# A change to a kernel

A Trainium2 kernel in Tile. Each change is traced through the code before it is run; then its result is given, and at the end why.

## The inputs

From the reference program:

~~~python
D_MODEL = 1024
BATCH = 1
SEQ = 256
DEPTH = 2
CHUNK = 64
N_A_LAYERS = max(1, DEPTH // 2)
N_B_LAYERS = DEPTH - N_A_LAYERS
GLA_HEADS = 4
GLA_DK = D_MODEL // 2 // GLA_HEADS
GLA_DV = D_MODEL // GLA_HEADS
GLA_GATE_RANK = 16
GLA_GATE_TAU = 16.0
GLA_HK = GLA_HEADS * GLA_DK
GLA_HV = GLA_HEADS * GLA_DV
GLA_IN = 2 * GLA_HK + 2 * GLA_HV + GLA_GATE_RANK
DIFF_HEADS = 8
DIFF_DH = D_MODEL // (2 * DIFF_HEADS)
DIFF_DV = 2 * DIFF_DH
DIFF_QK = DIFF_HEADS * DIFF_DH
Q_BLOCK = 128
REL_BUCKETS = 32
REL_MAX_DIST = 128
MOE_GROUPS = 4
MOE_EXPERTS_PER_GROUP = 4
MOE_EXPERTS = MOE_GROUPS * MOE_EXPERTS_PER_GROUP
MOE_TOPK = 2
MOE_FF = D_MODEL // 2
DEEPNORM_ALPHA = (2.0 * DEPTH) ** 0.25
DEEPNORM_BETA = (8.0 * DEPTH) ** -0.25
LN_EPS = 1e-5
NEG_INF = -1e30
kernel_name = 'hybrid_gla_diffattn_hmoe_yoco'
_drawn_inputs = setup_inputs
def setup_inputs(seed: int = 0) -> dict:
    key = jax.random.key(seed)
    ks = jax.random.split(key, 24)
    def nrm(k, shape, scale):
        return jax.random.normal(k, shape, jnp.float32) * scale
    D = D_MODEL
    return {
        'x': nrm(ks[0], (BATCH, SEQ, D), 1.0),
        'a_w_in': nrm(ks[1], (N_A_LAYERS, D, GLA_IN), D ** -0.5),
        'a_w_gate2': nrm(ks[2], (N_A_LAYERS, GLA_GATE_RANK, GLA_HK), GLA_GATE_RANK ** -0.5),
        'a_b_gate': nrm(ks[3], (N_A_LAYERS, GLA_HK), 0.1),
        'a_g_norm': 1.0 + nrm(ks[4], (N_A_LAYERS, GLA_HV), 0.02),
        'a_w_out': nrm(ks[5], (N_A_LAYERS, GLA_HV, D), GLA_HV ** -0.5 * DEEPNORM_BETA),
        'kv_w': nrm(ks[6], (D, 2 * DIFF_QK + DIFF_HEADS * DIFF_DV), D ** -0.5),
        'b_w_q': nrm(ks[7], (N_B_LAYERS, D, 2 * DIFF_QK), D ** -0.5),
        'b_lam_q1': nrm(ks[8], (N_B_LAYERS, DIFF_DH), 0.1),
        'b_lam_k1': nrm(ks[9], (N_B_LAYERS, DIFF_DH), 0.1),
        'b_lam_q2': nrm(ks[10], (N_B_LAYERS, DIFF_DH), 0.1),
        'b_lam_k2': nrm(ks[11], (N_B_LAYERS, DIFF_DH), 0.1),
        'b_g_sub': 1.0 + nrm(ks[12], (N_B_LAYERS, DIFF_DV), 0.02),
        'b_w_out': nrm(ks[13], (N_B_LAYERS, DIFF_HEADS * DIFF_DV, D), (DIFF_HEADS * DIFF_DV) ** -0.5 * DEEPNORM_BETA),
        'rel_table': nrm(ks[14], (REL_BUCKETS, DIFF_HEADS), 0.2),
        'moe_w_group': nrm(ks[15], (DEPTH, D, MOE_GROUPS), D ** -0.5),
        'moe_b_group': nrm(ks[16], (DEPTH, MOE_GROUPS), 0.01),
        'moe_w_router': nrm(ks[17], (DEPTH, D, MOE_EXPERTS), D ** -0.5),
        'moe_b_router': nrm(ks[18], (DEPTH, MOE_GROUPS, MOE_EXPERTS_PER_GROUP), 0.01),
        'moe_w_gate': nrm(ks[19], (DEPTH, MOE_EXPERTS, D, MOE_FF), D ** -0.5),
        'moe_w_up': nrm(ks[20], (DEPTH, MOE_EXPERTS, D, MOE_FF), D ** -0.5),
        'moe_w_down': nrm(ks[21], (DEPTH, MOE_EXPERTS, MOE_FF, D), MOE_FF ** -0.5 * DEEPNORM_BETA),
        'ln_g': 1.0 + nrm(ks[22], (DEPTH, 2, D), 0.02),
        'ln_b': nrm(ks[23], (DEPTH, 2, D), 0.02),
    }
def setup_inputs(seed=0):
    import zlib
    import numpy as np
    out = dict(_drawn_inputs(seed))
    spreads = {}
    factors = {'a_b_gate': 4.601,
     'a_g_norm': 7.799,
     'b_lam_k1': 8.0,
     'b_lam_q2': 8.0,
     'b_g_sub': 8.0,
     'moe_b_group': 7.457,
     'moe_b_router': 7.872}
    for name, (base, spread) in spreads.items():
        noise = np.random.default_rng([zlib.crc32(name.encode()), seed]).standard_normal(out[name].shape)
        drawn = base * np.exp(spread * noise) if base else spread * noise
        out[name] = jnp.asarray(drawn.astype(out[name].dtype))
    for name, factor in factors.items():
        out[name] = (out[name] * factor).astype(out[name].dtype)
    return out
~~~

## The kernel

This version passes the check below. Parts that the changes do not touch are left out, as marked.

~~~python
import math
import numpy as np
import concourse.bass as bass
import concourse.tile as tile
from concourse import mybir
from concourse._compat import with_exitstack
F32 = mybir.dt.float32
F32R = mybir.dt.float32r
I32 = mybir.dt.int32
AF = mybir.ActivationFunctionType
ALU = mybir.AluOpType
AX = mybir.AxisListType
PSUM = bass.MemoryType.PSUM
DRAM = bass.MemoryType.DRAM
D = 1024
S = 256
KC = D // 128
E = 16
FF = 512
ALPHA = math.sqrt(2.0)
EPS = 1e-5
LAM0 = 0.8 - 0.6 * math.exp(-0.3)
RING = 16
OFF = 1000.0
EARLY = 3
C_AN, C_M1, C_IND, C_IO, C_S4, C_ONE, C_SUM, C_ID, C_U = 0, 128, 256, 258, 322, 342, 343, 344, 472
NCB = 344
P_G, P_B, P_GN, P_GS, P_WR = 0, 32, 64, 72, 73
NPB = 73 + 512
R_BR, R_LAM, R_BG = 0, 40, 296
@with_exitstack
def body(ctx, tc, x, w_in, wa_out, kv_w, wq, wb_out, wg, wu, wd, gate2, rows, rtab, lng, lnb, cblob, pblob, onehot, out):
    nc = tc.nc
    pe, act, dve, pool, sp = nc.tensor, nc.scalar, nc.vector, nc.gpsimd, nc.sync
    const = ctx.enter_context(tc.tile_pool(name="const", bufs=1))
    ringp = ctx.enter_context(tc.tile_pool(name="ring", bufs=RING))
    spare = ctx.enter_context(tc.tile_pool(name="spare", bufs=1))
    small = ctx.enter_context(tc.tile_pool(name="small", bufs=1))
    psum = ctx.enter_context(tc.tile_pool(name="psum", bufs=1, space=PSUM))
    dram = ctx.enter_context(tc.tile_pool(name="dram", bufs=1, space=DRAM))
    uid = [0]
    def nm(s):
        uid[0] += 1
        return f"{s}{uid[0]}"
    def pA():
        return psum.tile([128, 512], F32, tag="A", bufs=4, name=nm("pA"))
    def pB():
        return psum.tile([128, 512], F32, tag="B", bufs=2, name=nm("pB"))
    def pC():
        return psum.tile([128, 512], F32, tag="C", bufs=2, name=nm("pC"))
    def sm(shape, tag, dt=F32, bufs=2):
        return small.tile(shape, dt, tag=tag, bufs=bufs, name=nm(tag))
    act.preload_act_table_set("natural_log_exp_and_others")
    cb = const.tile([128, NCB], F32, name="cb")
    xa = const.tile([128, 2, D], F32, name="xa")
    for b in range(2):
        sp.dma_start(xa[:, b], x[0, b * 128:(b + 1) * 128])
    ident_r = const.tile([128, 128], F32R, name="ident_r")
    ident = ident_r.bitcast(F32)
    zero_r = const.tile([128, 1], F32R, name="zero_r")
    iota = cb[:, C_IO:C_IO + 64]
    pb = const.tile([128, NPB], F32, name="pb")
    rw = const.tile([1, R_LAM], F32, name="rw")
    lnr = const.tile([64, 256], F32R, name="lnr")
    sel_r = const.tile([64, 32], F32R, name="sel_r")
    ones_r = const.tile([128, 128], F32R, name="ones")
    ones = ones_r.bitcast(F32)
    cmp_ = const.tile([128, 10, 4, 4], F32, name="cmp")
    pool.memset(cmp_, 0.0)
    def newton(y, v, t):
        dve.tensor_mul(t, y, y)
        dve.scalar_tensor_tensor(t, t, -0.5, v, op0=ALU.mult, op1=ALU.mult)
        dve.scalar_tensor_tensor(y, t, 1.5, y, op0=ALU.add, op1=ALU.mult)
    def newton_rsqrt(v, shape, tag):
        y = sm(shape, tag + "y")
        t = sm(shape, tag + "t")
        dve.tensor_scalar(y.bitcast(I32), v.bitcast(I32), 1, None, op0=ALU.arith_shift_right)
        dve.tensor_scalar(y.bitcast(I32), y.bitcast(I32), -1, 0x5F3759DF, op0=ALU.mult, op1=ALU.add)
        for _ in range(3):
            newton(y, v, t)
        return y
    last_hi = [None]
    def split_w(pool_, t, k, scale=None):
        src = t[k // 4][:, k % 4]
        hi = pool_.tile([128, 512], F32R, tag="hi", bufs=3, name=nm("hi"))
        last_hi[0] = hi
        lo = pool_.tile([128, 512], F32R, tag="lo", bufs=2, name=nm("lo"))
        if scale is None:
            act.activation(hi, src, AF.Copy)
            dve.tensor_sub(lo, src, hi)
        else:
            act.activation(hi, src, AF.Copy, scale=scale)
            dve.scalar_tensor_tensor(lo, src, scale, hi, op0=ALU.mult, op1=ALU.subtract)
        return hi, lo
    def mm3(o, l, r, first, last, skip=False):
        pe.matmul(o, l[0], r[0], start=first, stop=False, skip_group_check=skip)
        pe.matmul(o, l[0], r[1], start=False, stop=False, skip_group_check=skip)
        pe.matmul(o, l[1], r[0], start=False, stop=last, skip_group_check=skip)
    def proj_tok(pool_, t, xs, evac=None, scale=None, side=iter(())):
        ps = [pA(), pA()]
        ws = []
        def block(b, k):
            tk = slice(b * 128, b * 128 + 128)
            mm3(ps[b], [a[:, tk] for a in xs(k)], ws[k], k == 0, k == KC - 1)
        for k in range(KC):
# ... lines 106 to 113 left out
        if evac:
            for b in range(2):
                evac(b, ps[b])
        return ps
    def proj_T(pool_, t, x_, evac):
        ps = [pA(), pA()]
        for k in range(KC):
            hi, lo = split_w(pool_, t, k)
            for c in range(4):
                w = slice(c * 128, c * 128 + 128)
                o = ps[c // 2][:, (c % 2) * 256:(c % 2) * 256 + 256]
                mm3(o, (hi[:, w], lo[:, w]), (x_[0][:, k], x_[1][:, k]), k == 0 and c % 2 == 0, k == KC - 1, True)
        for j in range(2):
            evac(j, ps[j])
    def transposes(src, evac, kps=range(4)):
        for kp in kps:
            p = pC()
            for kk in range(2):
                k = 2 * kp + kk
                for b in range(2):
                    pe.transpose(p[:, kk * 256 + b * 128:kk * 256 + b * 128 + 128], src[:, b, k * 128:(k + 1) * 128], ident)
            evac(kp, p)
    def split_T(hl):
        def ev(kp, p):
            pv = p.rearrange("p (k t) -> p k t", k=2)
            hi, lo = hl(kp)
            act.activation(hi, pv, AF.Copy)
            dve.tensor_sub(lo, pv, hi)
        return ev
    def bcast_row(r, tile_):
        p = tile_()
        for q in range(2):
            pe.matmul(p[:, q * 256:q * 256 + 256], sel_r[:, 2 * r + q:2 * r + q + 1].broadcast_to([64, 128]), lnr, start=True, stop=True)
        return p
    def add_branch(st, ps, b, h, junk):
        v = xa[:, b, h * 512:(h + 1) * 512]
        dve.scalar_tensor_tensor(v, v, 1.0, ps, op0=ALU.mult, op1=ALU.add, accum_out=st[0][:, b, h:h + 1])
        act.activation(junk(), v, AF.Square, accum_out=st[1][:, b, h:h + 1])
    def norm_stats():
        return sm([128, 2, 2], "lns"), sm([128, 2, 2], "lnq")
    def norm_mean(st):
        nd = sm([128, 2], "lnm")
        for b in range(2):
            dve.tensor_scalar(nd[:, b:b + 1], st[0][:, b, 0:1], st[0][:, b, 1:2], -1.0 / D, op0=ALU.add, op1=ALU.mult)
        return nd
    def norm_rstd(st, nd):
        a = sm([128, 2], "lna")
        dve.tensor_mul(a, nd, nd)
        dve.tensor_scalar(a, a, -EPS, None, op0=ALU.add)
        v = sm([128, 2], "lnv")
        for b in range(2):
            dve.tensor_scalar(v[:, b:b + 1], st[1][:, b, 0:1], st[1][:, b, 1:2], 1.0 / D, op0=ALU.add, op1=ALU.mult)
        dve.tensor_sub(v, v, a)
        y = sm([128, 2], "lny")
        act.activation(y, v, AF.Abs_reciprocal_sqrt)
        newton(y, v, a)
        return y
    def ring_slot():
        return ringp.tile([128, 2048], F32, tag="ring", name=nm("W"))
    def load_cols(parts, between=None):
        res = []
        for j in range(2):
            t = ring_slot().rearrange("p (k f) -> p k f", k=4)
            q = 2 if j == 0 and between else 4
            for k in range(0, 4, q):
                f = 0
                for w, c0, n in parts:
                    r = j * 512 + k * 128
                    sp.dma_start(t[:, k:k + q, f:f + n], w[r:r + q * 128, c0:c0 + n].rearrange("(k p) f -> p k f", p=128))
                    f += n
            res.append(t)
            if j == 0 and between:
                between()
        return res
    def load_moe(layer, res):
        n, spares = 0, []
        for e in range(E):
            gu, dn = [], []
            res.append((gu, dn))
            for j in range(6):
                if n == RING:
                    spares = yield
                if e == 8 and j == 0:
                    yield
                n += 1
                t = spares.pop(0) if spares else ring_slot()
                if j < 4:
                    t = t.rearrange("p (g k f) -> p g k f", g=2, k=2)
                    for gi, w in enumerate((wg, wu)):
                        sp.dma_start(t[:, gi], w[layer, e, j * 256:j * 256 + 256].rearrange("(k p) f -> p k f", p=128))
                    gu.append(t)
                else:
                    t = t.rearrange("p (k f) -> p k f", k=2)
                    sp.dma_start(t, wd[layer, e, (j - 4) * 256:(j - 4) * 256 + 256].rearrange("(k p) f -> p k f", p=128))
                    dn.append(t)
        yield
    def spare_tile(i, shape, dt, name):
        return spare.tile(shape, dt, tag=f"x{i}", bufs=1, name=name)
    M0, M1 = [], []
    mix0 = tc.tile_pool(name="mix0", bufs=1)
    mp = mix0.__enter__()
    id_f, u_f = (mp.tile([128, 128], F32, tag="state", bufs=3, name=nm("cf")) for _ in range(2))
    act.dma_start(id_f, cblob[:, C_ID:C_ID + 128])
    dve.tensor_copy(ident_r, id_f)
    dve.tensor_scalar(ones_r, id_f, 0.0, 1.0, op0=ALU.mult, op1=ALU.add)
    dve.tensor_scalar(zero_r, id_f[:, 0:1], 0.0, None, op0=ALU.mult)
    lrw = mp.tile([128, KC, 32], F32, tag="jk", name="lrw")
    pool.memset(lrw, 0.0)
    pool.memset(lrw[:, :, 17:18], 1.0)
    g2 = mp.tile([128, 512], F32, tag="g2", name="g2")
    dve.memset(g2, 0.0)
    def gate_loads():
        sp.dma_start(cb, cblob[:, 0:NCB])
        sp.dma_start(u_f, cblob[:, C_U:C_U + 128])
        sp.dma_start(lrw[:, :, 0:16], w_in[0, :, 3072:3088].rearrange("(k p) f -> p k f", p=128))
        for c in range(4):
            sp.dma_start(g2[32 * c:32 * c + 16], gate2[0])
        sp.dma_start(g2[16:17], rows[0:1, R_BG:R_BG + 512])
    head_cols = lambda h: [(w_in[0], h * 128, 128), (w_in[0], 512 + h * 128, 128), (w_in[0], 1024 + h * 256, 256)]
    u_r = const.tile([128, 128], F32R, name="u_r")
    W_h = [load_cols(head_cols(0), gate_loads)]
    tab = mp.tile([64, 1024], F32, tag="o", name="tab")
# ... lines 236 to 244 left out
    lamv = mp.tile([1, 256], F32, tag="lamv", name="lamv")
# ... lines 246 to 251 left out
    tvd = dram.tile([8, 384], F32, name="tvd")
# ... lines 253 to 266 left out
    def last_loads():
        late["m"].send([spare_tile(j, [128, 2048], F32, nm("W")) for j in range(2)])
        next(late["m"])
    wrg, rowb = [], []
    def constants():
        dve.tensor_add(sel_r, ident[0:64, 0:32], ident[0:64, 32:64])
        act.activation(u_r, u_f, AF.Copy)
        act.activation(lnr, lnf, AF.Copy)
        dve.tensor_sub(lnr[32:64], lnf[32:64], lnr[32:64])
        for layer in range(2):
            i = 2 * layer
            w = pb[:, P_WR + 256 * layer:P_WR + 256 * layer + 256].rearrange("p (k e) -> p k e", k=KC)
            t = const.tile([128, KC, 32], F32, name=f"wrg{layer}")
            pool.tensor_mul(t, w, pb[:, P_G + 8 * i:P_G + 8 * i + 8].unsqueeze(2).broadcast_to([128, KC, 32]))
            u = mp.tile([128, KC, 32], F32, tag="jk", name=nm("wb"))
            pool.tensor_mul(u, w, pb[:, P_B + 8 * i:P_B + 8 * i + 8].unsqueeze(2).broadcast_to([128, KC, 32]))
            r = sm([128, 2, 20], "rsum", bufs=1)
            for j, a in enumerate((t, u)):
                dve.tensor_reduce(r[:, j], a[:, :, 0:20].rearrange("p k e -> p e k"), op=ALU.add, axis=AX.X)
            p = pC()
            pe.matmul(p[:, 0:40], ones, r.rearrange("p j e -> p (j e)"), start=True, stop=True)
            pe.matmul(p[:, 20:40], ones[0:1, :], rw[:, R_BR + 20 * layer:R_BR + 20 * layer + 20], start=False, stop=True, skip_group_check=True)
            rb = const.tile([128, 2, 20], F32, name=f"rowb{layer}")
            dve.tensor_copy(rb, p[:, 0:40].rearrange("p (j e) -> p j e", j=2))
            wrg.append(t)
            rowb.append(rb)
        p = pB()
        pe.matmul(p[0:8, 0:384], rt, oh32, start=True, stop=True)
        tv = mp.tile([8, 384], F32, tag="g2", name="tv")
        dve.tensor_scalar(tv, p[0:8, 0:384], -1.0, None, op0=ALU.mult)
        pool.dma_start(tvd, tv)
        lp = mp.tile([1, 2, 64], F32, tag="lp", name="lp")
# ... lines 299 to 304 left out
        dve.tensor_scalar(ls[:, 3:4], ls[:, 2:3], -LAM0, None, op0=ALU.add)
        p = pB()
        pe.matmul(p[:, 0:1], ones[0:1, :], ls[:, 3:4], start=True, stop=True)
        nlam = sm([128, 1], "nlam", bufs=1)
        dve.tensor_copy(nlam, p[:, 0:1])
        gsub = sm([128, 1], "gsub", bufs=1)
        dve.tensor_scalar(gsub, pb[:, P_GS:P_GS + 1], 1.0 - LAM0, None, op0=ALU.mult)
        return nlam, gsub
    def residual(idx, scale):
        s = sm([128, 2, 2], "hsum2")
        for h in range(2):
            hs = slice(h * 512, h * 512 + 512)
            for i in range(2):
                p = bcast_row(8 * i + 2 * idx + h, pC)
                for b in range(2):
                    if i == 0:
                        dve.scalar_tensor_tensor(xa[:, b, hs], xa[:, b, hs], scale(b), p, op0=ALU.mult, op1=ALU.mult)
                    else:
                        dve.scalar_tensor_tensor(xa[:, b, hs], p, ALPHA, xa[:, b, hs], op0=ALU.mult, op1=ALU.add, accum_out=s[:, b, h:h + 1])
                    yield
        m = sm([128, 2], "piv")
        for b in range(2):
            dve.tensor_scalar(m[:, b:b + 1], s[:, b, 0:1], s[:, b, 1:2], -1.0 / D, op0=ALU.add, op1=ALU.mult)
            dve.tensor_scalar(xa[:, b], xa[:, b], m[:, b:b + 1], None, op0=ALU.add)
            yield
    def out_norm(mp, layer, slots, xs, scale, xtf):
        st = norm_stats()
        junk = lambda: mp.tile([128, 512], F32, tag="hi", bufs=3, name=nm("junk"))
        pl = pB()
        for h in range(2):
            ps = proj_tok(mp, slots[h], xs, scale=scale)
            if h == 1:
                act.activation(sm([128, 2], "warm"), last_hi[0][:, 0:2], AF.Abs_reciprocal_sqrt, scale=0.0, bias=1.0)
            for b in range(2):
                add_branch(st, ps[b], b, h, junk)
            for b in range(2):
                bs = slice(b * 128, b * 128 + 128)
                p = pC()
                for kk in range(4):
                    k = 4 * h + kk
                    pe.transpose(p[:, kk * 128:kk * 128 + 128], xa[:, b, k * 128:k * 128 + 128], ident)
                xt, src = xtf(h, b), p.rearrange("p (k t) -> p k t", k=4)
                if b == 0:
                    dve.tensor_copy(xt, src)
                else:
                    act.activation(xt, src, AF.Copy)
                for c in range(4):
                    pe.matmul(pl[32 * c:32 * c + 32, bs], wrg[layer][:, 4 * h + c], xt[:, c], start=h == 0 and b == 0, stop=h == 1, skip_group_check=True)
        nd = norm_mean(st)
        lt = mp.tile([128, S], F32, tag="hi", bufs=3, name=nm("lt"))
        dve.tensor_copy(lt, pl[:, 0:256])
        rstd = norm_rstd(st, nd)
        pl = pB()
        for b in range(2):
            pe.matmul(pl[:, b * 20:b * 20 + 20], lt[:, b * 128:b * 128 + 128], cb[:, C_S4:C_S4 + 20], start=True, stop=True)
        lg = sm([128, 10, 4], "lg")
        lgf = lg.rearrange("p g e -> p (g e)")
# ... lines 362 to 368 left out
    def moe(layer, M, lg, rstd, nd, side=None):
        with tc.tile_pool(name=f"moe{layer}", bufs=1) as mp:
            xg_tiles = {}
            xhi = mp.tile([128, 2, D], F32R, name="xhi")
            xlo = mp.tile([128, 2, D], F32R, name="xlo")
            def zero(p):
                pe.matmul(p, zero_r.broadcast_to([128, 128]), zero_r.broadcast_to([128, 512]), start=True, stop=False, skip_group_check=True)
# ... lines 376 to 395 left out
            dve.tensor_mul(sel, top, goh.unsqueeze(3).broadcast_to([128, 2, 4, 4]))
            pp = pC()
            sv = sel.rearrange("p b g e -> p b (g e)")
            pe.matmul(pp[:, 0:32], u_r, sel.rearrange("p b g e -> p (b g e)"), start=True, stop=True)
            pe.matmul(pp[:, 16:32], ones_r, sv[:, 0], start=False, stop=True, skip_group_check=True)
            pc = pB()
            pe.matmul(pc[0:1, 0:16], ones_r[:, 0:1], sv[:, 0], start=True, stop=False)
            pe.matmul(pc[0:1, 0:16], ones_r[:, 0:1], sv[:, 1], start=False, stop=True)
            cnt = sm([1, E + 1], "cnt", I32)
            dve.tensor_copy(cnt[:, 0:E], pc[0:1, 0:16])
# ... lines 406 to 408 left out
            OH = {}
            def one_hot(g):
                OH[g] = mp.tile([128, 2, 4, 64], F32R, tag="OH", bufs=2, name=nm("OH"))
                for b in range(2):
                    dve.tensor_tensor(OH[g][:, b],
                                      posm[:, b, 4 * g:4 * g + 4].unsqueeze(2).broadcast_to([128, 4, 64]),
                                      iota.unsqueeze(1).broadcast_to([128, 4, 64]), op=ALU.is_equal)
            gcol, bcol = P_G + 16 * layer, P_B + 16 * layer
            def gather(ohs, n, evac):
                per = min(512 // n, KC)
                for k in range(KC):
                    if k % per == 0:
                        p = pC()[:, 0:per * n].rearrange("p (k s) -> p k s", k=per)
                    q = 0
                    for b in range(2):
                        for xs in (xhi, xlo):
                            pe.matmul(p[:, k % per], xs[:, b, k * 128:(k + 1) * 128], ohs(b), start=q == 0, stop=q == 3)
                            q += 1
                    if k % per == per - 1:
                        evac(k + 1 - per, p)
            def gather_group(g):
                one_hot(g)
                t = mp.tile([128, KC, 256], F32, tag="xg", bufs=1, name=nm("xg"))
                def evac(k, p):
                    for i in range(2):
                        gc, bc = (pb[:, c + k + i:c + k + i + 1] for c in (gcol, bcol))
                        if k % 4:
                            act.activation(t[:, k + i], p[:, i], AF.Identity, scale=gc, bias=bc)
                        else:
                            dve.tensor_scalar(t[:, k + i], p[:, i], gc, bc, op0=ALU.mult, op1=ALU.add)
                gather(lambda b: OH[g][:, b].rearrange("p e s -> p (e s)"), 256, evac)
                xg_tiles[g] = t
            dve.tensor_sub(xlo[:, 1], xa[:, 1], xhi[:, 1])
            gather_group(0)
            mx = sm([128, 10], "mx")
# ... lines 444 to 459 left out
            def s_prep(e, ohv, m, tag="st", bufs=2):
                w2 = mp.tile([128, 2, 2, m], F32, tag="ohw", bufs=2, name=nm("ohw"))
                for b in range(2):
                    dve.tensor_scalar(w2[:, b], ohv(b).unsqueeze(1).broadcast_to([128, 2, m]), cw[:, b, e:e + 1], None, op0=ALU.mult)
                p = pC()
                for b in range(2):
                    pe.transpose(p[0:2 * m, b * 128:b * 128 + 128], w2[:, b].rearrange("p d s -> p (d s)"), ident)
                st = mp.tile([128, S], F32R, tag=tag, bufs=bufs, name=nm("st"))[0:2 * m]
                dve.tensor_scalar(st, p[0:2 * m, 0:256], 0.0, None, op0=ALU.is_gt)
                ws = sm([128, 1], "w" + tag, bufs=bufs)
                jk = mp.tile([128, S], F32, tag="jk", bufs=1, name=nm("jk"))
                act.activation(jk[0:2 * m], p[0:2 * m, 0:256], AF.Copy, accum_out=ws[0:2 * m])
                return st, ws
            def gu_part(e, js, xg, p, nt):
                m, fw = 128 // nt, FF // nt
                for j in js:
                    w = M[e][0][j]
                    for kk in range(2):
                        k = 2 * j + kk
                        for c in range(nt):
                            pe.matmul(p[c * m:c * m + m, 0:2 * fw].rearrange("p (g f) -> p g f", g=2), xg(k), w[:, :, kk, c * fw:c * fw + fw],
                                      start=k == 0, stop=k == KC - 1)
            def act_part(p, nt, tag="hd"):
                fw = FF // nt
                sl = mp.tile([128, fw], F32, tag="sl", bufs=1, name=nm("sl"))
                act.activation(sl, p[:, 0:fw], AF.Silu)
                h = mp.tile([128, fw], F32, tag=tag, bufs=1, name=nm("hd"))
                dve.tensor_mul(h, sl, p[:, fw:2 * fw])
                return h
            def tr_part(h, nt):
                n = 4 // nt
                pt = pC()
                for c in range(n):
                    pe.transpose(pt[:, c * 128:c * 128 + 128], h[:, c * 128:c * 128 + 128], ident)
                ht = mp.tile([128, n, 128], F32, tag="ht", bufs=2, name=nm("ht"))
                dve.tensor_copy(ht, pt[:, 0:n * 128].rearrange("p (c t) -> p c t", c=n))
                return ht
            def down_part(e, ht, ws, nt):
                m, n, w = 128 // nt, 4 // nt, D // nt
                p = [pB(), pC()]
                for q in range(4):
                    for c in range(nt):
                        pe.matmul(p[2 * c // nt][c * m:c * m + m, 0:w], ht[:, q % n, (q // n) * m:(q // n) * m + m], M[e][1][q // 2][:, q % 2, c * w:c * w + w],
                                  start=q == 0, stop=q == 3)
                o = [mp.tile([128, 512], F32R, tag="o", bufs=2, name=nm("o"))[0:2 * m] for _ in range(2)]
                for c in range(nt):
                    h, f = 2 * c // nt, slice(c * w % 512, c * w % 512 + w)
                    src, a = p[h][c * m:c * m + m, 0:w], h * m
                    hi, lo = o[h][a:a + m, f], o[h][m - a:2 * m - a, f]
                    act.activation(hi, src, AF.Copy, scale=ws[a:a + m, 0:1])
                    dve.scalar_tensor_tensor(lo, src, ws[a:a + m, 0:1], hi, op0=ALU.mult, op1=ALU.subtract)
                return o
            def scatter(st, o, last):
                for b in range(2):
                    for c in range(2):
                        pe.matmul(y[b][c], st[:, b * 128:b * 128 + 128], o[c], start=False, stop=last, skip_group_check=True)
            def overflow(e, base, nt):
                m, w, n = 128 // nt, D // nt, KC // nt
                oh = mp.tile([128, 2, 64], F32, tag="ohx", bufs=1, name=nm("ohx"))
                pm = sm([128, 2], "pmx", bufs=1)
                dve.tensor_scalar(pm, posm[:, :, e], -float(base), None, op0=ALU.add)
                for b in range(2):
                    dve.tensor_scalar(oh[:, b], iota, pm[:, b:b + 1], None, op0=ALU.is_equal)
                p = pC()
                for q in range(4):
                    for c in range(nt):
                        pe.matmul(p[c * m:c * m + m, 0:w], oh[:, q // 2, 0:m], (xhi, xlo)[q % 2][:, q // 2, c * w:c * w + w].bitcast(F32),
                                  start=q == 0, stop=q == 3)
                xr = mp.tile([128, w], F32, tag="o", bufs=2, name=nm("xr"))
                act.activation(xr, p[:, 0:w], AF.Copy)
                p = pC()
                for j in range(n):
                    pe.transpose(p[:, j * 128:j * 128 + 128], xr[:, j * 128:j * 128 + 128], ident)
                xg = mp.tile([128, KC, m], F32, tag="o", bufs=2, name=nm("xgx"))
                xv = xg.rearrange("p (c j) m -> p j c m", j=n)
                gv, bv = (pb[:, c:c + KC].rearrange("p (c j) -> p j c", j=n).unsqueeze(3).broadcast_to([128, n, nt, m]) for c in (gcol, bcol))
                dve.tensor_mul(xv, p[:, 0:w].rearrange("p (j c m) -> p j c m", j=n, c=nt), gv)
                dve.tensor_add(xv, xv, bv)
                p = pB()
                gu_part(e, range(4), lambda k: xg[:, k], p, nt)
                h = act_part(p, nt, "jk")
                st, ws = s_prep(e, lambda b: oh[:, b, 0:m], m, "sl", 1)
                scatter(st, down_part(e, tr_part(h, nt), ws, nt), True)
            def general(e):
                n = nc.values_load(cnt[0:1, e:e + 1], min_val=0, max_val=S)
                with tc.If(n > 64):
                    overflow(e, 64, 4)
                    with tc.If(n > 96):
                        overflow(e, 96, 2)
                        with tc.If(n > 160):
                            overflow(e, 160, 2)
                            with tc.If(n > 224):
                                overflow(e, 224, 4)
            n = nc.values_load(cnt[0:1, E:E + 1], min_val=0, max_val=S)
            with tc.If(n > 64):
                for e in range(EARLY):
                    general(e)
            prev = None
            for e in range(E):
                g = e // 4
                if e % 4 == 0 and e:
                    gather_group(g)
                sl4 = slice((e % 4) * 64, (e % 4) * 64 + 64)
                xg = lambda k, t=xg_tiles[g], s=sl4: t[:, k, s]
                p = pB()
                gu_part(e, (0, 1), xg, p, 2)
                if prev is not None:
                    o = down_part(e - 1, tr_part(prev[0], 2), prev[2], 2)
                sp_ = s_prep(e, lambda b: OH[g][:, b, e % 4], 64)
                gu_part(e, (2, 3), xg, p, 2)
                if prev is not None:
                    scatter(prev[1], o, False)
                h = act_part(p, 2)
                if e >= EARLY:
                    general(e)
                prev = (h, *sp_)
                if e == 5:
                    for _ in residual(2 * layer, lambda b: ALPHA):
                        pass
                if e == 9 and side:
                    side()
            o = down_part(E - 1, tr_part(prev[0], 2), prev[2], 2)
            act.activation(sm([128, 2], "warm"), o[0][:, 0:2], AF.Abs_reciprocal_sqrt, scale=0.0, bias=1.0)
            scatter(prev[1], o, True)
            st = norm_stats()
            for b in range(2):
                for h in range(2):
                    add_branch(st, y[b][h], b, h, lambda: mp.tile([128, 512], F32, tag="o", bufs=2, name=nm("junk")))
            nd = norm_mean(st)
            if layer == 0:
                for b in range(2):
                    dve.tensor_scalar(xa[:, b], xa[:, b], nd[:, b:b + 1], None, op0=ALU.add)
                return norm_rstd(st, nd)
            hs = [slice(0, 512), slice(512, 1024)]
            gp = [bcast_row(4 * layer + 2 + h, pB) for h in range(2)]
            bp = [bcast_row(8 + 4 * layer + 2 + h, pC) for h in range(2)]
            for b in range(2):
                for h in range(2):
                    dve.scalar_tensor_tensor(xa[:, b, hs[h]], xa[:, b, hs[h]], nd[:, b:b + 1], gp[h], op0=ALU.add, op1=ALU.mult)
            rstd = norm_rstd(st, nd)
            for b in range(2):
                for h in range(2):
                    dve.scalar_tensor_tensor(xa[:, b, hs[h]], xa[:, b, hs[h]], rstd[:, b:b + 1], bp[h], op0=ALU.mult, op1=ALU.add)
                    (sp if h else act).dma_start(out[0, b * 128:b * 128 + 128, hs[h]], xa[:, b, hs[h]])
    xhi = mp.tile([128, KC, S], F32R, tag="xhi", name="xThi")
    xlo = spare_tile(0, [128, KC, S], F32R, "xTlo")
    ps = [pB(), pB(), pC(), pC()]
    for b in range(2):
        for k in range(KC):
            pe.transpose(ps[2 * b + k // 4][:, k % 4 * 128:k % 4 * 128 + 128], xa[:, b, k * 128:(k + 1) * 128], id_f)
    for h in range(2):
        for b in range(2):
            ks, ts, pv = slice(4 * h, 4 * h + 4), slice(b * 128, b * 128 + 128), ps[2 * b + h].rearrange("p (k t) -> p k t", k=4)
            act.activation(xhi[:, ks, ts], pv, AF.Copy)
            dve.tensor_sub(xlo[:, ks, ts], pv, xhi[:, ks, ts])
    xs = lambda k: (xhi[:, k], xlo[:, k])
    lek = spare_tile(1, [128, 2, 2, 512], F32, "lek")
    la, ek = lek[:, 0], lek[:, 1]
    dec = sm([128, 4, 4], "dec", bufs=1)
    s = sm([128, 2], "hsum", bufs=1)
    def gate():
        pl = pB()
        for r in range(4):
            for c in range(4):
                k = 4 * (r // 2) + c
                pe.matmul(pl[32 * c:32 * c + 32, 0:256], lrw[:, k], xs(k)[r % 2].bitcast(F32), start=r == 0, stop=r == 3)
        lrT = mp.tile([128, S], F32, tag="jk", name="lrT")
        dve.tensor_scalar(lrT, pl[:, 0:256], cb[:, C_ONE:C_ONE + 1], None, op0=ALU.add)
        yield
        pd = pC()
        for b in range(2):
            pe.matmul(pd[:, 16 + b:17 + b], lrT[:, b * 128:b * 128 + 128], cb[:, C_SUM:C_SUM + 1], start=True, stop=True)
        dve.tensor_copy(s, pd[:, 16:18])
        for b in range(2):
            pz = pB()
            pe.matmul(pz, lrT[:, b * 128:b * 128 + 128], g2, start=True, stop=True)
            act.activation(ek[:, b], pz, AF.Abs)
            act.activation(ek[:, b], ek[:, b], AF.Exp, scale=-1.0)
            act.activation(ek[:, b], ek[:, b], AF.Ln, bias=1.0)
            dve.scalar_tensor_tensor(la[:, b], pz, 0.0, ek[:, b], op0=ALU.min, op1=ALU.subtract)
            yield
        for b in range(2):
            p = pB()
            pe.matmul(p, cb[:, C_M1:C_M1 + 128], la[:, b], start=True, stop=True)
            act.activation(ek[:, b], p, AF.Exp)
            yield
        for h in range(4):
            for b in range(2):
                pe.matmul(pd[:, (h * 2 + b) * 2:(h * 2 + b) * 2 + 2], la[:, b, h * 128:h * 128 + 128], cb[:, C_IND:C_IND + 2], start=True, stop=True)
        act.activation(dec, pd[:, 0:16].rearrange("p (h c) -> p h c", h=4), AF.Exp)
    def head_proj(h, side=iter(())):
        pq, pk = pA(), [pA(), pA()]
        for k in range(KC):
            hi, lo = split_w(mp, W_h[h], k)
            mm3(pq[:, 0:256], (hi[:, 0:128], lo[:, 0:128]), (xhi[:, k], xlo[:, k]), k == 0, k == KC - 1)
            for b in range(2):
                tk = slice(b * 128, b * 128 + 128)
                mm3(pk[b][:, 0:384], (xhi[:, k, tk], xlo[:, k, tk]), (hi[:, 128:512], lo[:, 128:512]), k == 0, k == KC - 1)
            if 0 < k < 7:
                next(side, None)
        hq = mp.tile([128, 1024], F32, tag="hq", bufs=2, name=nm("hq"))
        qT = hq[:, 0:256]
        kd = hq[:, 256:512].rearrange("p (b f) -> p b f", b=2)
        v = hq[:, 512:1024].rearrange("p (b f) -> p b f", b=2)
        act.activation(qT, pq[:, 0:256], AF.Copy, scale=128 ** -0.5)
        for b in range(2):
            if h:
                dve.tensor_mul(kd[:, b], pk[b][:, 0:128], ek[:, b, h * 128:h * 128 + 128])
                act.activation(v[:, b], pk[b][:, 128:384], AF.Copy)
            elif b:
                dve.tensor_copy(kd[:, b], pk[b][:, 0:128])
                dve.tensor_copy(v[:, b], pk[b][:, 128:384])
            else:
                act.activation(kd[:, b], pk[b][:, 0:128], AF.Copy)
                act.activation(v[:, b], pk[b][:, 128:384], AF.Copy)
        if h == 0:
            for _ in side:
                pass
            pool.tensor_mul(kd, kd, ek[:, :, 0:128])
        return qT, kd, v
    def head_scan(h, qT, kd, v):
        st = None
        po = pC()
        for b in range(2):
            pk = [pB(), pB()]
            for cc in range(2):
                rs = slice(cc * 64, cc * 64 + 64)
                pe.matmul(pk[cc][:, 0:256], kd[rs, b], v[rs, b], start=True, stop=True)
            for cc in range(2):
                c = 2 * b + cc
                ns = mp.tile([128, 256], F32, tag="state", bufs=3, name=nm("state"))
                if c == 0:
                    dve.tensor_copy(ns, pk[cc][:, 0:256])
                else:
                    dve.scalar_tensor_tensor(ns, st, dec[:, h, c:c + 1], pk[cc][:, 0:256], op0=ALU.mult, op1=ALU.add)
                st = ns
                pe.matmul(po[cc * 64:cc * 64 + 64, b * 256:b * 256 + 256], qT[:, c * 64:c * 64 + 64], ns, start=True, stop=True)
        act.activation(o_sb[:, :, h * 256:h * 256 + 256], po.rearrange("p (b d) -> p b d", b=2), AF.Copy)
    o_sb = None
    prev = None
    for h in range(4):
        cur = head_proj(h, gate() if h == 0 else iter(()))
        if h == 0:
            nlam, gsub = constants()
            o_sb = mp.tile([128, 2, D], F32, tag="o", name="o_sb")
# ... lines 705 to 707 left out
        if h == 1:
            for b in range(2):
                pool.tensor_scalar(xa[:, b], xa[:, b], ALPHA, s[:, b:b + 1], op0=ALU.mult, op1=ALU.add)
    head_scan(3, *prev)
    ssq = sm([128, 2, 4], "ssq", bufs=1)
    for h in range(4):
        for b in range(2):
            jk = mp.tile([128, 256], F32, tag="jk", bufs=1, name=nm("jk"))
            act.activation(jk, o_sb[:, b, h * 256:h * 256 + 256], AF.Square, accum_out=ssq[:, b, h:h + 1])
    dve.tensor_scalar(ssq, ssq, 1.0 / 256, EPS, op0=ALU.mult, op1=ALU.add)
    rs_ = newton_rsqrt(ssq, [128, 2, 4], "gla")
    og = []
    srt = spare_tile(1, [128, 2, 2, 512], F32, "srt")
    for j in range(2):
        sr = srt[:, j]
        proj_tok(mp, W_r[j], xs, lambda b, p: act.activation(sr[:, b], p, AF.Silu))
        for b in range(2):
            for h in range(2 * j, 2 * j + 2):
                vv = o_sb[:, b, h * 256:h * 256 + 256]
                dve.scalar_tensor_tensor(vv, vv, rs_[:, b, h:h + 1], sr[:, b, (h % 2) * 256:(h % 2) * 256 + 256], op0=ALU.mult, op1=ALU.mult)
        if j == 0:
            late_loads()
            hl = [mp.tile([128, 4, S], F32R, tag="hq", bufs=2, name=nm("ogT")) for _ in range(2)]
        else:
            t = mp.tile([128, 2, 4, S], F32R, tag="xhi", name="ogT1")
            hl = [t[:, 0], t[:, 1]]
        transposes(o_sb, split_T(lambda kp: tuple(a[:, 2 * (kp % 2):2 * (kp % 2) + 2] for a in hl)), range(2 * j, 2 * j + 2))
        og.append(hl)
    ogs = lambda k: (og[k // 4][0][:, k % 4], og[k // 4][1][:, k % 4])
    xt0 = mp.tile([128, 2, 2, 4, 128], F32, tag="o", name="xt0")
    rt_ = out_norm(mp, 0, W_o0, ogs, lambda k: pb[:, P_GN + k:P_GN + k + 1], lambda h, b: xt0[:, h, b])
    mix0.__exit__(None, None, None)
    def flip():
        T1 = late["T1"]
        late["T"] = T = spare_tile(0, [128, 8, 256], F32, "T")
        for q in range(4):
            p = pC()
            pe.matmul(p, cb[:, C_AN:C_AN + 128], T1[:, 2 * q:2 * q + 2].rearrange("p h j -> p (h j)"), start=True, stop=True)
            act.activation(T[:, 2 * q:2 * q + 2].rearrange("p h j -> p (h j)"), p, AF.Copy)
        pool.memset(T[0:64, :, 192:256], 1e30)
    rstd = moe(0, M0, *rt_, flip)
    with tc.tile_pool(name="mix1", bufs=1) as mp:
        xhi = mp.tile([128, KC, S], F32R, tag="xhi", name="x1Thi")
        xlo = mp.tile([128, KC, S], F32R, tag="xlo", name="x1Tlo")
        dg = mp.tile([128, 2, 128], F32, tag="qk", name="dg")
        for b in range(2):
            dve.tensor_scalar(dg[:, b], ident, rstd[:, b:b + 1], None, op0=ALU.mult)
        for kp in range(4):
            p = pC()
            for kk in range(2):
                for b in range(2):
                    c = (2 * kp + kk) * 128
                    pe.matmul(p[:, kk * 256 + b * 128:kk * 256 + b * 128 + 128], xa[:, b, c:c + 128], dg[:, b], start=True, stop=True)
            f = mp.tile([128, 2, 256], F32, tag="sc", bufs=2, name=nm("f"))
            for kk in range(2):
                k = 2 * kp + kk
                g, bb = pb[:, P_G + 8 + k:P_G + 9 + k], pb[:, P_B + 8 + k:P_B + 9 + k]
                pk = p[:, kk * 256:kk * 256 + 256]
                act.activation(xhi[:, k], pk, AF.Identity, scale=g, bias=bb)
                dve.tensor_scalar(f[:, kk], pk, g, bb, op0=ALU.mult, op1=ALU.add)
            dve.tensor_sub(xlo[:, 2 * kp:2 * kp + 2], f, xhi[:, 2 * kp:2 * kp + 2])
        xs = lambda k: (xhi[:, k], xlo[:, k])
        v, T = spare_tile(1, [128, 2, D], F32, "v1"), late["T"]
        ra = sm([128, 2], "ra")
        dve.tensor_scalar(ra, rstd, ALPHA, None, op0=ALU.mult)
        steps = residual(1, lambda b: ra[:, b:b + 1])
        def proj_v(j):
            proj_tok(mp, late["v"][j], xs, lambda b, p: act.activation(v[:, b, j * 512:j * 512 + 512], p, AF.Copy), side=steps)
        proj_v(0)
        last_loads()
        es = sm([128, 2, 8, 2], "es", bufs=1)
        og = v
        def scores(hp, qk):
            res = []
            for hh in range(2):
                h = 2 * hp + hh
                rs = slice(hh * 64, hh * 64 + 64)
                wt_ = mp.tile([128, 3, 128], F32, tag="ws", bufs=4, name=nm("ws"))
                for b in range(2):
                    n = 128 * (b + 1)
                    p = pB()
                    sc = mp.tile([128, 2, 256], F32, tag="sc", bufs=2, name=nm("sc"))
                    m_ = sm([128, 2], "mrow", bufs=4)
                    for w in range(2):
                        pe.matmul(p[:, w * 256:w * 256 + n], qk[rs, w, b * 128:b * 128 + 128], qk[rs, 2 + w, 0:n], start=True, stop=True)
                    for w in range(2):
                        dve.tensor_tensor_reduce(out=sc[:, w, 0:n], in0=p[:, w * 256:w * 256 + n], in1=T[:, h, 256 - n:256], scale=1.0, scalar=3e38,
# ... lines 795 to 804 left out
        def pv(hp, ws):
            po = pA()
            for hh in range(2):
# ... lines 808 to 811 left out
                wt = mp.tile([128, 3, 128], F32, tag="wt", bufs=1, name=nm("wt"))
# ... lines 813 to 833 left out
        for hp in range(4):
            qk = mp.tile([128, 4, S], F32, tag="qk", bufs=1, name=nm("qk"))
# ... lines 836 to 840 left out
        ohi = mp.tile([128, KC, S], F32R, tag="xhi", name="og1Thi")
        olo = mp.tile([128, KC, S], F32R, tag="xlo", name="og1Tlo")
# ... lines 843 to 847 left out
        xtq = mp.tile([128, 2, 4, 128], F32, tag="qk", name="xtq")
        xt1 = lambda h, b: xtq[:, b] if h else mp.tile([128, 4, 128], F32, tag="sc", bufs=2, name=nm("xts"))
        rt_ = out_norm(mp, 1, late["o"], lambda k: (ohi[:, k], olo[:, k]), lambda k: gsub[:, 0:1], xt1)
    moe(1, M1, *rt_)
def _rel_onehot():
    rel = np.arange(-255, 129, dtype=np.int64)
    n = np.abs(rel)
    large = np.where(n < 12, 8, 0)
    for lo, v in ((12, 9), (16, 10), (23, 11), (32, 12), (46, 13), (64, 14), (91, 15)):
        large = np.where(n >= lo, v, large)
    bucket = np.where(rel > 0, 16, 0) + np.where(n < 8, n, large)
    oh = np.zeros((32, 384), np.float32)
    oh[bucket, np.arange(384)] = 1.0
    return oh
# ... lines 862 to 874 left out
def kernel(**inputs):
# ... lines 876 to 895 left out
    for name, v in arrs:
        v = np.ascontiguousarray(v)
        arrays[f"in_{name}_dram"] = v
        args.append(nc.dram_tensor(f"in_{name}_dram", v.shape, mybir.dt.from_np(v.dtype), kind="ExternalInput").ap())
    args.append(nc.dram_tensor("out_0_dram", (1, S, D), F32, kind="ExternalOutput").ap())
# ... lines 901 to 905 left out
~~~

## The check

Each version is built for the chip and then run in the instruction-level simulator with its race detector on. The run must end, and the outputs must be finite and agree with the reference within bounds. A version can fail by a data race, a semaphore race, a deadlock, NaN or inf, wrong values, a read of memory that it has not written, or a refusal by the build. The simulator fills memory that was never written with NaN and refuses most reads of bytes that still belong to an earlier tile. Tile gives a tile its slot at its first write; tiles of one tag take their slots in the order in which the code first writes them, while other ready work may be reordered; a deadlock over slots is found when the kernel is built.

## Change 1, to the kernel above

~~~diff
--- before.py
+++ after.py
@@ -167,6 +167,12 @@
         y = sm([128, 2], "lny")
         act.activation(y, v, AF.Abs_reciprocal_sqrt)
         newton(y, v, a)
+        return y
+    def rsqrt_var(mv):
+        v, t, y = (sm([128, 2], g) for g in ("lnv", "lna", "lny"))
+        dve.tensor_scalar(v, mv[:, :, 1], EPS, None, op0=ALU.add)
+        act.activation(y, v, AF.Abs_reciprocal_sqrt)
+        newton(y, v, t)
         return y
     def ring_slot():
         return ringp.tile([128, 2048], F32, tag="ring", name=nm("W"))
@@ -576,27 +582,39 @@
                 if e == 5:
                     for _ in residual(2 * layer, lambda b: ALPHA):
                         pass
+                    for b in range(2):
+                        for h in range(2):
+                            v = xa[:, b, h * 512:h * 512 + 512]
+                            hi, lo = (mp.tile([128, 512], F32R, tag="o", bufs=2, name=nm("res")) for _ in range(2))
+                            act.activation(hi, v, AF.Copy)
+                            dve.tensor_sub(lo, v, hi)
+                            for a in (hi, lo):
+                                pe.matmul(y[b][h], ident_r, a, start=False, stop=False, skip_group_check=True)
                 if e == 9 and side:
                     side()
             o = down_part(E - 1, tr_part(prev[0], 2), prev[2], 2)
             act.activation(sm([128, 2], "warm"), o[0][:, 0:2], AF.Abs_reciprocal_sqrt, scale=0.0, bias=1.0)
             scatter(prev[1], o, True)
-            st = norm_stats()
-            for b in range(2):
+            mv = sm([128, 2, 2], "mv")
+            nd, rs = sm([128, 2], "lnm"), []
+            hs = [slice(0, 512), slice(512, 1024)]
+            for b in range(2):
+                bn = sm([128, 2, 6], "bn")
                 for h in range(2):
-                    add_branch(st, y[b][h], b, h, lambda: mp.tile([128, 512], F32, tag="o", bufs=2, name=nm("junk")))
-            nd = norm_mean(st)
+                    dve.bn_stats(bn[:, h], y[b][h])
+                dve.bn_aggr(mv[:, b], bn.rearrange("p h s -> p (h s)"))
+                dve.tensor_scalar(nd[:, b:b + 1], mv[:, b, 0:1], -1.0, None, op0=ALU.mult)
             if layer == 0:
                 for b in range(2):
-                    dve.tensor_scalar(xa[:, b], xa[:, b], nd[:, b:b + 1], None, op0=ALU.add)
-                return norm_rstd(st, nd)
-            hs = [slice(0, 512), slice(512, 1024)]
+                    for h in range(2):
+                        act.activation(xa[:, b, hs[h]], y[b][h], AF.Identity, bias=nd[:, b:b + 1])
+                return rsqrt_var(mv)
             gp = [bcast_row(4 * layer + 2 + h, pB) for h in range(2)]
             bp = [bcast_row(8 + 4 * layer + 2 + h, pC) for h in range(2)]
             for b in range(2):
                 for h in range(2):
-                    dve.scalar_tensor_tensor(xa[:, b, hs[h]], xa[:, b, hs[h]], nd[:, b:b + 1], gp[h], op0=ALU.add, op1=ALU.mult)
-            rstd = norm_rstd(st, nd)
+                    dve.scalar_tensor_tensor(xa[:, b, hs[h]], y[b][h], nd[:, b:b + 1], gp[h], op0=ALU.add, op1=ALU.mult)
+            rstd = rsqrt_var(mv)
             for b in range(2):
                 for h in range(2):
                     dve.scalar_tensor_tensor(xa[:, b, hs[h]], xa[:, b, hs[h]], rstd[:, b:b + 1], bp[h], op0=ALU.mult, op1=ALU.add)
~~~

### Trace

1. The diff, hunk by hunk.
- Hunk 1 adds `rsqrt_var`: `small` tags "lnv", "lna", "lny" ([128, 2], bufs 2); it reads `mv[:, :, 1]`.
- Hunk 2, at `e == 5`: splits `xa` into F32R `hi`/`lo` tiles of tag "o" (bufs 2, [128, 512]) and adds them by `ident_r` matmuls into the PSUM tiles `y[b][h]`.
- Hunk 2, tail: `norm_stats`, `add_branch` and `norm_mean` give way to `bn_stats`/`bn_aggr` on `y`, with new tags "mv" [128, 2, 2] and "bn" [128, 2, 6], and `nd` under "lnm".
- Layer 0 branch: ScalarE writes `xa` from `y[b][h]` with bias `nd`, then returns `rsqrt_var(mv)`.
- Layer 1 branch: `in0` of the first `scalar_tensor_tensor` moves from `xa` to `y[b][h]`; `in1` stays `gp[h]`; `rstd` comes from `rsqrt_var`.

2. `rsqrt_var`. `v` is written as variance plus `EPS`; the old code formed sumsq/D − (mean² − EPS), the same quantity. `y` is written by the activation. `t` is first written by `dve.tensor_mul(t, y, y)` inside `newton`, before any read. With two slots of "lny": the `out_norm` rstd of layer 0 takes one, the `moe` rstd the other, and the third tile (layer 1 `out_norm`) needs the first released. The allocation sequence is one tile per norm, and the first tile's printed use is as an argument of `moe(0, ...)`, which ends earlier. The slots suffice as far as the printed lines go.

3. Slots of tag "o" at `e == 5`. Can the new tiles close a cycle? In trip 5, `down_part(4, ...)` writes two "o" tiles and `scatter(prev[1], o, False)` reads them in the same trip, ahead of the new block. `general(5)` sits in a `tc.If` before it. Trip (b=0, h=0): `hi` takes a slot freed by scatter, `lo` the other; `dve.tensor_sub(lo, v, hi)` needs only `hi`; the two matmuls release both. Trip (0,1) and the last trip (1,1) reuse the slots after the matmuls of the trip before. Trip `e == 6` then takes them in `down_part(5, ...)`. At most two tiles are live, and each release depends only on earlier code. The size is 512 × 4 = 2048 bytes, equal to the existing "o" tiles, so no SBUF growth comes from here.

4. The accumulation into `y`. The allocation of `y` lies in lines 376 to 395, which are left out. The printed lines show that `y[b][c]` is a matmul destination in `scatter`: `pe.matmul(y[b][c], st[...], o[c], start=False, ...)`. The Trainium skill, "Trainium Kernel Development and Optimization", states that TensorE writes to PSUM only, so every `y[b][h]` is a PSUM tile of 512 fp32 columns, one bank. By trip 5, scatters for experts 0 to 4 have written all 128 partitions and 512 columns of each tile, so the written-bits are set and the new `start=False` matmuls add. No `start=True` matmul on those banks appears in the new code. Operands: `ident_r` [128, 128] F32R, written by `dve.tensor_copy(ident_r, id_f)`; moving operand [128, 512] F32R, within one bank. `v` is read after `residual` finishes its last write `dve.tensor_scalar(xa[:, b], ...)`, a dependency Tile tracks. The sum `hi + lo` restores `xa`, so `y` ends as residual plus expert output, the value `add_branch` used to form in `xa`.

5. Statistics. `bn[:, h]` is [128, 6], written for h = 0, 1 before `bn_aggr` reads the 12 values; b = 0 and b = 1 use the two "bn" slots. `mv[:, b]` is written before `nd[:, b:b + 1]` reads column 0. `bn_stats` has a single PSUM input, read by VectorE after the last scatter. The Trainium skill does not say what layout `bn_stats` and `bn_aggr` produce or how many elements they accept, so the order mean, variance and the width 6 stay an open point; the verdict does not lean on it. The new tiles hold 16 and 48 bytes per partition, too small to sum. The removed block took its waits on the "o" junk tiles and on "lns"/"lnq" with it; the wait for the final scatter now sits on `bn_stats`.

6. Slots of "lnm". `moe` receives one `nd` from `out_norm` and now allocates another. Two tiles, bufs 2. The second is first written after `bn_aggr`. In layer 1, `norm_mean` in `out_norm` needs the first layer 0 tile released, which belongs to the finished `moe(0, ...)`. Nothing waits in a circle.

7. Layer 0 branch. `act.activation(xa[:, b, hs[h]], y[b][h], AF.Identity, bias=nd[:, b:b + 1])` reads one PSUM operand and an SBUF pointer. Could ScalarE and VectorE meet on one bank? For b = 0 ScalarE waits on `nd[:, 0:1]`, which follows `bn_stats` of `y[0][0]` and `y[0][1]`; VectorE then works on `y[1][*]`, other tiles in other banks. For b = 1 the same chain holds through `nd[:, 1:2]`. The write to `xa` follows the reads at `e == 5` as a tracked write-after-read. The result is `y − mean`, what the old branch left in `xa`. This branch is sound.

8. Layer 1 branch. The line is `dve.scalar_tensor_tensor(xa[:, b, hs[h]], y[b][h], nd[:, b:b + 1], gp[h], op0=ALU.add, op1=ALU.mult)`. Where do its inputs live? `y[b][h]` is PSUM by step 4. `gp[h]` is `bcast_row(4 * layer + 2 + h, pB)`: `p = tile_()` calls `pB`, which is `psum.tile([128, 512], F32, tag="B", ...)` from the pool with `space=PSUM`, and `return p` hands that tile back with no copy. For layer 1: trip (0,0) reads `y[0][0]` and row 6 in a "B" bank, trip (0,1) `y[0][1]` and row 7, the last trip `y[1][1]` and row 7. `nd` is an SBUF pointer scalar. The Trainium skill, "PSUM — Partial Sum Buffer", states that a VectorE instruction may take at most one tensor input from PSUM, that trn2 given two reads the second as zeros without an error, and that pointer scalars do not count. Before the change `in0` was `xa` in SBUF, leaving one PSUM input. All four instructions now carry two, an operand combination the hardware rule forbids. On the chip the product would be zero and the output would be the `bp` row alone.

9. The last loop, `scalar_tensor_tensor(xa, xa, rstd, bp[h], ...)`, keeps one PSUM input, and the output DMAs read `xa` in SBUF after that write.

10. Weighing. Steps 2 to 7 and 9 find no race, no slot cycle and no unwritten read; the `bn_stats` layout is open. Step 8 finds a fault present on every schedule, fixed by where the tiles are allocated and so visible at build time, before any simulation. The forecast is a refusal by the build for a VectorE instruction with two PSUM tensor inputs. Should the build let it through, zeros for `gp` would give finite wrong values, the second-ranked outcome.

Verdict before the run: the build refuses it (chance of passing: 7 in 100).

### Result

The version was refused by the build.

~~~text
AssertionError: scalar_tensor_tensor: in0 and in1 cannot both be in PSUM; an instruction reads at most one non-scalar input from PSUM (copy one to SBUF first)
  line 920, in kernel: body(tc, *args)
  line 869, in body: moe(1, M1, *rt_)
  line 616, in moe: dve.scalar_tensor_tensor(xa[:, b, hs[h]], y[b][h], nd[:, b:b + 1], gp[h], op0=ALU.add, op1=ALU.mult)
~~~

## Trying a fix

Step 8 found it: line 616 is that `scalar_tensor_tensor`, with in0 `y[b][h]` and in1 `gp[h]`, reached through `moe(1, M1, *rt_)`. One tensor must pass through SBUF; moving `y[b][h]` suits, since `xa` already awaits it and `gp` needs no new tile.

~~~diff
--- before.py
+++ after.py
@@ -614,5 +614,6 @@
             for b in range(2):
                 for h in range(2):
-                    dve.scalar_tensor_tensor(xa[:, b, hs[h]], y[b][h], nd[:, b:b + 1], gp[h], op0=ALU.add, op1=ALU.mult)
+                    act.activation(xa[:, b, hs[h]], y[b][h], AF.Identity, bias=nd[:, b:b + 1])
+                    dve.tensor_mul(xa[:, b, hs[h]], xa[:, b, hs[h]], gp[h])
             rstd = rsqrt_var(mv)
             for b in range(2):
~~~

ScalarE now writes `y` minus its mean into `xa`, as the layer 0 branch does, and VectorE multiplies that SBUF operand by `gp[h]`, its only PSUM input. The product is unchanged; no tile or slot is added, and Tile tracks the new dependency through `xa`. What remains is a fault the refusal hid: the `bn_aggr` layout of step 5, or values outside the bounds. Layer 0 used the same calls and the build did not refuse them when it traced them, which weighs for a pass. Chance of passing: 86 in 100.

The patched version passed the check.

The pass confirms that the patch cures the fault for the check: VectorE's multiply now has `gp[h]` as its one PSUM input. It also clears the forecast's remaining doubts, the `bn_aggr` layout and the bounds, for these inputs; the patched version was not run on a chip. Given up is the direct VectorE read of `y[b][h]` in this line: each of the four multiplies now follows a ScalarE pass that writes its part of `xa`.

## Why change 1 failed

The deciding rule comes from the build and, for VectorE, from the Trainium skill, "PSUM — Partial Sum Buffer": an instruction reads at most one tensor input from PSUM, pointer scalars not counted. Before the change the same line also read `gp[h]`, but its first input was `xa` in SBUF. Layer 0 leaves by `return rsqrt_var(mv)` before reaching it.

On a chip. The build refuses this version, so no program exists and nothing reaches a chip.

The trace in hindsight. Step 8 decided it, on the line that the message names. Its rows 6 and 7 and its four instructions recount correctly.

Step 4 took the memory of `y` from its use in `scatter`, the allocation being left out; the message confirms PSUM. Step 2 rested on left-out uses of the first "lny" tile, and step 6 on left-out uses of the incoming `nd`. Step 5 left the `bn_stats`/`bn_aggr` layout open; the patched version keeps those lines and agrees with the reference in the simulator, which settles the doubt for the check alone. The run shows no second fault behind the refusal.

To carry over. When a change moves an input of a VectorE instruction from an SBUF tile to a PSUM tile, such as a matmul accumulator, trace the other tensor input to its pool, through helpers such as `bcast_row` that return a PSUM tile, and count the non-scalar PSUM inputs: at most one is allowed.
